# A change to a kernel

A Trainium2 kernel in raw Bass. Each change is traced through the code before it is run; then its result is given, and at the end why.

## The inputs

From the reference program:

~~~python
D_MODEL = 1024
BATCH = 1
SEQ = 512
DEPTH = 2
DEC_BATCH = 1
DEC_SEQ = 256
PAST_LEN = 128
HEAD_DIM = 64
N_ATT_HEADS = 8
N_KV_HEADS = 2
ATT_WIDTH = N_ATT_HEADS * HEAD_DIM
KV_WIDTH = N_KV_HEADS * HEAD_DIM
WINDOW = 128
BLOCK = 128
ROT_DIM = HEAD_DIM // 4
ROPE_THETA = 500000.0
MLSTM_WIDTH = D_MODEL - ATT_WIDTH
N_MLSTM_HEADS = 4
MLSTM_HEAD_DIM = MLSTM_WIDTH // N_MLSTM_HEADS
CHUNK = 128
CONV_WIDTH = 3
MIX_WIDTH = ATT_WIDTH + MLSTM_WIDTH
OFF_AQ = 0
OFF_AK = OFF_AQ + ATT_WIDTH
OFF_AV = OFF_AK + KV_WIDTH
OFF_MQ = OFF_AV + KV_WIDTH
OFF_MK = OFF_MQ + MLSTM_WIDTH
OFF_MV = OFF_MK + MLSTM_WIDTH
OFF_MO = OFF_MV + MLSTM_WIDTH
OFF_G = OFF_MO + MLSTM_WIDTH
N_GATE_COLS = 4 * N_MLSTM_HEADS
IN_WIDTH = OFF_G + N_GATE_COLS
N_MEM = 256
N_X_HEADS = 4
X_HEAD_DIM = D_MODEL // N_X_HEADS
N_EXPERTS = 16
N_GROUPS = 4
EXPERTS_PER_GROUP = N_EXPERTS // N_GROUPS
TOP_K = 2
D_FF_EXPERT = 512
MOE_BLOCK = 128
ALPHA = (2.0 * DEPTH) ** 0.25
BETA = (8.0 * DEPTH) ** -0.25
~~~

The reference program's inputs, by name, type and shape:

~~~text
x_prompt: float32 [1, 512, 1024]
x_sample: float32 [1, 256, 1024]
mem_prompt: float32 [1, 256, 1024]
mem_sample: float32 [1, 256, 1024]
w_in: float32 [2, 1024, 2832]
gate_bias: float32 [2, 16]
conv_w: float32 [2, 3, 1024]
conv_b: float32 [2, 1024]
attn_sink: float32 [2, 8]
attn_norm_g: float32 [2, 512]
mlstm_norm_g: float32 [2, 512]
w_out: float32 [2, 1024, 1024]
ln1_g: float32 [2, 1024]
ln1_b: float32 [2, 1024]
wq_mem: float32 [2, 1024, 1024]
wkv_mem: float32 [2, 1024, 2048]
wo_mem: float32 [2, 1024, 1024]
ln2_g: float32 [2, 1024]
ln2_b: float32 [2, 1024]
router_w: float32 [1024, 16]
router_bias: float32 [16]
w_gate: float32 [2, 16, 1024, 512]
w_up: float32 [2, 16, 1024, 512]
w_down: float32 [2, 16, 512, 1024]
ln3_g: float32 [2, 1024]
ln3_b: float32 [2, 1024]
~~~

## The kernel

This version passes the check below. Parts that the changes do not touch are left out, as marked.

~~~python
from contextlib import ExitStack
import numpy as np
import concourse.bass as bass
from concourse import mybir
F32 = mybir.dt.float32
F32R = mybir.dt.float32r
I32 = mybir.dt.int32
U32 = mybir.dt.uint32
ALU = mybir.AluOpType
ACT = mybir.ActivationFunctionType
AX = mybir.AxisListType
P = 128
DEPTH = 2
D = 1024
KD = D // P
SEQS = (512, 256)
T = sum(SEQS)
NC = T // P
# ... lines 19 to 25 left out
ATT = NH * HD
# ... lines 27 to 30 left out
HALF = ROT // 2
# ... lines 32 to 37 left out
XD = D // XH
NE = 16
GROUPS = 4
# ... lines 41 to 47 stand in the diff
FAR = 1.0e6
C_ID, C_STRICT, C_ONES, C_MASK = 0, 128, 256, 384
# ... lines 50 to 53 left out
C_FWD = C_SIN + NC * HALF
# ... lines 55 to 61 stand in the diff
SW_DIR = 1280
# ... lines 63 to 66 left out
Z_S, Z_PT = 0, GRP * 384
# ... lines 68 to 74 stand in the diff
    c[:, C_ONES:C_ONES + P] = 1.0
    c[:, C_MASK:C_MASK + P] = np.where(p[None, :] >= p[:, None], 0.0, NEG)
    c[:, C_MASK + 2 * P:C_MASK + 3 * P] = np.where(p[None, :] <= p[:, None], 0.0, NEG)
# ... lines 78 to 87 left out
    c[4:8, C_BWD] = 1.0
# ... lines 89 to 94 stand in the diff
          + [("v", c) for c in range(NC)] + [("o", c) for c in range(NC)])
# ... lines 96 to 99 left out
OUT_ORDER = ([("yt", c, 1) for c in range(4)] + [("wo", 0, 0), ("wo", 0, 1)] + [("yt", c, 1) for c in (4, 5)]
             + [("wo", c, h) for c in (1, 2) for h in range(2)] + [("mt", k) for k in range(KD)]
# ... lines 102 to 110 stand in the diff
    s = SEQ_OF[c]
    lo, hi = max(c - 1, BASE[s]), min(c + 1, BASE[s] + CHUNKS[s] - 1)
    return lo, hi - lo + 1, (lo - c + 1) * P
def tile_plan():
    place, used, turn = {}, [0] * 8, {}
    def add(key, banks):
        b = banks[turn.get(banks, 0) % len(banks)]
        turn[banks] = turn.get(banks, 0) + 1
        place[key] = (b, used[b])
        used[b] += 1
# ... lines 121 to 158 left out
    for key in OUT_ORDER:
        add(key, every)
    for keys in QUARTERS:
        for key in keys:
# ... lines 163 to 171 left out
    for i in range(12):
# ... lines 173 to 175 left out
        if i % 4 == 3:
            for m in range(4):
                add(("ox", i // 4, m), (3, 4))
            if i // 4:
                for c in (2 * (i // 4) - 2, 2 * (i // 4) - 1):
# ... lines 181 to 188 stand in the diff
            add(("xn", c, h), every)
    return place, before_experts
# ... lines 191 to 198 left out
UNIT = {name: n for n, (name, _) in enumerate(UNITS)}
AHEAD = SLOTS
assert DEPTH == 2 and [name for name, _ in UNITS[:AHEAD]] == ["kvg", "q", "mk"]
def build_program(nc, x_prompt, x_sample, mem_prompt, mem_sample, w_in, gate_bias, conv_w, conv_b, attn_sink,
# ... lines 203 to 210 stand in the diff
        def sem(name):
            s = ctx.enter_context(nc.semaphore(name))
            return s
        layer_sems = []
        def lsem(name):
            s = sem(name)
            layer_sems.append(s)
            return s
# ... lines 219 to 226 left out
        xT = xt_t[:, :].rearrange("p (k t) -> p k t", k=KD)
# ... lines 228 to 233 left out
        rrow = sb("running_max_rows", T)
        cst = sb("constants", C_ALL)
# ... lines 236 to 241 left out
        rbias = sb("router_bias_rows", NE)
        zn = sb("z_by_token", NC * 8)
# ... lines 244 to 249 stand in the diff
        one = cst[:, C_ONE:C_ONE + 1]
        def unit_view(name, cols, k=KD):
            s = UNIT[name] % SLOTS
            return ring[:, s * 4096:s * 4096 + k * cols].rearrange("p (k n) -> p k n", k=k)
# ... lines 254 to 284 left out
        xb = xt_t[:, 0:1024]
# ... lines 286 to 289 left out
        yb = xt_t[:, 3584:4608]
        zero_rows = y[:, NC - 1, ATT:D]
        r_at = [0]
        def rt(n, dt=F32):
            a = y_t[:, r_at[0]:r_at[0] + n]
# ... lines 295 to 310 stand in the diff
        router_loaded = sem("router_loaded")
        ahead = [sem(f"unit_loaded_ahead{n}") for n in range(AHEAD)]
        start_turned = sem("x_turned")
        start_left = sem("x_left_taken")
        start_right = sem("x_right_taken")
        zeros_made = sem("zeros_made")
        zeros_stored = sem("zeros_stored")
# ... lines 318 to 347 left out
        x_ready = lsem("x_ready")
# ... lines 349 to 357 stand in the diff
        d_loaded = lsem("down_weights_loaded")
        xT_filled = lsem("block_xT_filled")
# ... lines 360 to 373 left out
        y_stored = lsem("block_y_stored")
# ... lines 375 to 381 left out
        def tile_filled(eng, key):
            b, use = TILES[key]
            eng.wait_ge(filled[b], use + 1)
        def tile_drained(eng, key):
            b, use = TILES[key]
            eng.wait_ge(drained[b], use + 1)
        def bank_of(key):
            return banks[TILES[key][0]]
        def drain_sem(key):
            return drained[TILES[key][0]]
# ... lines 392 to 409 left out
        X_PARTS = ((0, 2), (2, 2), (4, 2))
# ... lines 411 to 417 stand in the diff
                load_ahead(sp, 0)
                sp.dma_start(rw_t[:, :].rearrange("p (k e) -> p k e", k=KD),
                             router_w.rearrange("(k p) e -> p k e", p=P)).then_inc(router_loaded, 16)
                sp.dma_start(rbias[:, :], router_bias.partition_broadcast(P)).then_inc(router_loaded, 16)
# ... lines 422 to 449 left out
        with nc.Fori(0, DEPTH) as l:
            with nc.Block() as block:
                @block.sync
                def _(sp):
# ... lines 454 to 469 left out
                    for n, (name, last) in enumerate(UNITS[AHEAD:], AHEAD):
                        load_unit(name, last, n)
# ... lines 472 to 497 stand in the diff
                    with sp.If(l < DEPTH - 1):
                        sp.wait_ge(ln_gained, 2)
                        sp.wait_ge(g_filled, n_blocks + 1)
                        sp.wait_ge(u_filled, n_blocks + 1)
                        sp.wait_ge(y_filled, 2 * n_blocks + 1)
# ... lines 503 to 509 left out
                def _(pool):
                    nc.gpsimd.memset(va[:, :, :, MD:MD + 1], 1.0).then_inc(ones_made, 1)
                    m = 0
                    for g, (h, s) in enumerate(ML_GROUPS):
                        for sc in range(CHUNKS[s]):
                            for d in range(2):
                                pool.wait_ge(d_exp, m + 1)
                                diag = dec[:, m // 2 % 2, d, 0:P] if d == 0 else dec[:, m // 2 % 2, d, sc * P:(sc + 1) * P]
                                sign = 1 if d == 0 else -1
# ... lines 519 to 533 stand in the diff
                    for c in range(NC):
# ... lines 535 to 545 stand in the diff
                    def step(ins):
                        steps[0] += 1
                        ins.then_inc(act_done, 1)
                        act.wait_ge(act_done, steps[0])
                    signals = {}
                    def own(sem_):
                        signals[sem_.name] = signals.get(sem_.name, 0) + 1
                        act.wait_ge(sem_, signals[sem_.name])
# ... lines 554 to 593 left out
                    def stream_tile(key):
# ... lines 595 to 603 left out
                        elif key[0] == "v":
                            tile_filled(act, key)
                            nc.scalar.activation(va[:, key[1], :, 0:MD], bank_of(key)[:, :].rearrange("p (h d) -> p h d", h=MH),
                                                 ACT.Copy).then_inc(drain_sem(key), 1)
                            tile_drained(act, key)
# ... lines 609 to 615 stand in the diff
# ... lines 616 to 657 left out
                            tile_drained(act, ("rb", g, 0))
                            tile_drained(act, ("rb", g, 1))
# ... lines 660 to 781 left out
                    nc.scalar.activation(xpt[:, 2 * hp:2 * hp + 2, :, P:2 * P],
                                         bank_of(key)[:, :].rearrange("p (h m t) -> p h m t", h=2, m=MC),
                                         ACT.Copy).then_inc(drain_sem(key), 1)
# ... lines 785 to 798 stand in the diff
                    load_ln(2, ln3_g, ln3_b)
                    act.wait_ge(ids_ready, 1)
                    n_blocks = act.value_load(r_nbi[0:1, 0:1], min_val=1, max_val=BLOCKS)
                    act.sem_inc(g_ready, 1)
                    act.sem_inc(yl_ready, 1)
# ... lines 804 to 812 left out
                    with act.Fori(0, n_blocks) as b:
# ... lines 814 to 822 left out
                        act.wait_ge(y_stored, 16 * b + 16)
                        act.wait_ge(y_filled, 2 * b + 2)
                        nc.scalar.activation(yb[:, 0:512], banks[5][:, :], ACT.Copy).then_inc(yl_ready, 1)
                        act.wait_ge(yl_ready, b + 2)
                        act.wait_ge(yr_ready, b + 2)
                        act.dma_start(slots_y.rearrange("(b p) d -> b p d", p=P)[b], yb).then_inc(y_stored, 16)
                    act.preload_act_table_set("natural_log_exp_and_others")
                    for c in range(NC + 1):
                        if c < NC:
# ... lines 832 to 843 left out
                def _(dve):
                    steps = [0]
                    def step(ins):
                        steps[0] += 1
                        ins.then_inc(dve_done, 1)
                        dve.wait_ge(dve_done, steps[0])
                    signals = {}
                    def own(sem_):
                        signals[sem_.name] = signals.get(sem_.name, 0) + 1
                        dve.wait_ge(sem_, signals[sem_.name])
# ... lines 854 to 1009 left out
                    for g in range(10):
                        if g < 8:
                            h, s = ML_GROUPS[g]
                            n = CHUNKS[s]
                            for sc in range(n):
                                key = ("st", g, sc)
                                tile_filled(dve, key)
                                for d in range(2):
                                    dve.wait_ge(d_masked, m + 1)
                                    lo, hi = (sc, n) if d == 0 else (0, sc + 1)
                                    ins = v.tensor_tensor(sw_at(g, d, n, sc, lo, hi), bank_of(key)[:, lo * P:hi * P],
# ... lines 1021 to 1046 left out
                        if g >= 2:
# ... lines 1048 to 1051 left out
                            for t in range(CHUNKS[s]):
                                o_ = y[:, BASE[s] + t, ATT + h * MD:ATT + (h + 1) * MD]
                                ins = v.scalar_tensor_tensor(out=o_, in0=hsc[:, gg % 2, t, :], scalar=st[:, b + t:b + t + 1],
# ... lines 1055 to 1057 left out
                    def ln_stats(i, c):
                        o = 40 + 2 * (i % 2)
                        b = st[:, 70:82]
                        v.bn_stats(b[:, 0:6], x[:, c, 0:512])
                        step(v.bn_stats(b[:, 6:12], x[:, c, 512:D]))
                        v.bn_aggr(st[:, o:o + 2], b).then_inc(ln_var, 1)
                        own(ln_var)
                    def ln_apply(i, c):
                        o = 40 + 2 * (i % 2)
                        dve.wait_ge(ln_rows_loaded[i // NC], 32)
                        dve.wait_ge(ln_rstd, i + 1)
                        step(v.scalar_tensor_tensor(out=x[:, c, :], in0=x[:, c, :], scalar=st[:, o:o + 1], in1=lng,
                                                    op0=ALU.subtract, op1=ALU.mult))
# ... lines 1071 to 1084 stand in the diff
                        ln_apply(i, c)
                    def low_quarter(q):
                        dve.wait_ge(w_hi, q + 1)
                        hi, low = quarter_parts(q)
                        v.tensor_tensor(low, quarter_raw(q), hi.bitcast(F32), ALU.subtract).then_inc(w_lo, 1)
# ... lines 1090 to 1123 left out
                    for i in range(12):
# ... lines 1125 to 1127 left out
                        if i % 4 == 3:
                            cp = i // 4
                            for mm in (1, 3):
                                key = ("ox", cp, mm)
                                tile_filled(dve, key)
                                v.tensor_copy(xT[:, 2 * mm:2 * mm + 2, cp * 256:(cp + 1) * 256],
                                              bank_of(key)[:, :].rearrange("p (k t) -> p k t", k=2)).then_inc(drain_sem(key), 1)
                                tile_drained(dve, key)
# ... lines 1136 to 1152 stand in the diff
                        vi = val.rearrange("p (g i) -> p g i", i=4).unsqueeze(3).broadcast_to(four)
                        vj = val.rearrange("p (g j) -> p g j", j=4).unsqueeze(2).broadcast_to(four)
                        tri = cst[:, C_TRI:C_TRI + 16].rearrange("p (i j) -> p i j", i=4).unsqueeze(1).broadcast_to(four)
                        v.tensor_tensor(b1, vj, vi, ALU.is_gt)
                        step(v.tensor_tensor(b2, vj, vi, ALU.is_equal))
# ... lines 1158 to 1217 stand in the diff
                    n_blocks = dve.value_load(r_nbi[0:1, 0:1], min_val=1, max_val=BLOCKS)
                    dve.sem_inc(h_done, 1)
                    dve.sem_inc(yr_ready, 1)
# ... lines 1221 to 1243 left out
                def _(pe):
                    def take(key):
                        b, use = TILES[key]
                        if use:
                            pe.wait_ge(drained[b], use)
                        return banks[b]
                    def done(ins, key):
                        ins.then_inc(filled[TILES[key][0]], 1)
# ... lines 1252 to 1262 left out
                    def product(key, n, lhs, rhs, ks=KD):
                        ps = take(key)
                        for k in range(ks):
                            ins = pe.matmul(ps[:, 0:n], lhs(k), rhs(k), start=(k == 0), stop=(k == ks - 1))
                        done(ins, key)
# ... lines 1268 to 1460 left out
                    def cross_scores(i):
# ... lines 1462 to 1465 left out
                        for h in range(2):
                            for k in range(2):
                                j = 2 * (2 * hp + h) + k
# ... lines 1469 to 1481 stand in the diff
                        if i + 2 < 12:
# ... lines 1483 to 1485 left out
                        if i % 4 == 3:
# ... lines 1487 to 1499 left out
                            if cp:
# ... lines 1501 to 1503 left out
                                cross_out(2 * cp - 1)
                    for m in range(4):
# ... lines 1506 to 1540 stand in the diff
                    pe.sem_inc(u_filled, 1)
                    pe.sem_inc(y_filled, 1)
# ... lines 1543 to 1604 left out
def kernel(**inputs):
# ... lines 1606 to 1608 left out
    arrays, args = {}, []
    for name in _INS:
        a = np.ascontiguousarray(inputs[name])
# ... lines 1612 to 1618 stand in the diff
    return tuple(r.results[0][f"out_{i}"] for i in range(2))
~~~

## The check

Each version is built for the chip and then run in the instruction-level simulator with its race detector on. The run must end, and the outputs must be finite and agree with the reference within bounds. A version can fail by a data race, a semaphore race, a deadlock, NaN or inf, wrong values, a read of memory that it has not written, or a refusal by the build. The simulator fills memory that was never written with NaN and refuses most reads of bytes that still belong to an earlier tile.

## Change 1, to the kernel above

~~~diff
--- before.py
+++ after.py
@@ -41,7 +41,10 @@
 EPG = NE // GROUPS
 FF = 512
 BLOCKS = (2 * T - NE) // P + NE
-XBLOCKS = BLOCKS + 1
+XBLOCKS = BLOCKS + 2
+EXPERT_ROWS = T
+EXPERT_BLOCKS = EXPERT_ROWS // P
+ID_COLS = 16
 ALPHA = (2.0 * DEPTH) ** 0.25
 NEG = -1e30
 SLOTS = 3
@@ -55,7 +58,9 @@
 C_BWD, C_EPS_LN, C_EPS_RMS, C_ONE = C_FWD + 1, C_FWD + 2, C_FWD + 3, C_FWD + 4
 C_STEP = C_FWD + 5
 C_IOTA = C_STEP + NC
-C_ALL = C_IOTA + XBLOCKS
+C_BASE = C_IOTA + XBLOCKS
+C_ALL = C_BASE + NE
+C_ROWS = C_ALL + NC * ID_COLS
 M_QT, M_KT, M_KV, M_CONV = 0, 3072, 3840, 5376
 M_V = M_CONV + 8 * T
 M_ALL = M_V + NC * MH * (MD + 1)
@@ -68,7 +73,7 @@
 Z_R, Z_H = 0, 1024
 Z_ALL = 3080
 def constants():
-    c = np.zeros((P, C_ALL), np.float32)
+    c = np.zeros((P, C_ROWS), np.float32)
     p = np.arange(P)
     c[:, C_ID:C_ID + P] = np.eye(P)
     c[:, C_STRICT:C_STRICT + P] = p[:, None] < p[None, :]
@@ -89,6 +94,9 @@
     c[:, C_EPS_LN], c[:, C_EPS_RMS], c[:, C_ONE] = 1e-5, 1e-6, 1.0
     c[:, C_STEP:C_STEP + NC] = P * np.arange(NC)
     c[:, C_IOTA:C_IOTA + XBLOCKS] = np.arange(XBLOCKS)
+    c[:, C_BASE:C_BASE + NE] = EXPERT_ROWS * np.arange(NE)
+    tokens = (p[:, None] + P * np.arange(NC)[None, :]).astype(np.int32)
+    c[:, C_ALL:] = np.repeat(tokens, ID_COLS, axis=1).view(np.float32)
     return c
 GROUP_ORDER = [(c, n) for c in range(NC) for n in range(NKV)]
 STREAM = ([("cv", 4 + j, s) for j in range(4) for s in range(2)] + [("cv", j, s) for j in range(4) for s in range(2)]
@@ -102,9 +110,9 @@
              + [("wo", c, h) for c in range(3, NC) for h in range(2)])
 QUARTERS = [[("km", 2 * q), ("km", 2 * q + 1)] for q in range(4)] + [[("vm", q, 0), ("vm", q, 1)] for q in range(4)]
 ROUTER_PARTS = ((0, 4), (4, 1), (5, 1))
-ROUTER_ORDER = ([("wx", 4, 0), ("wx", 4, 1)] + [("x3", c, h) for c in (0, 1) for h in range(2)] + [("wx", 5, 0), ("wx", 5, 1)]
-                + [("x3", c, h) for c in (2, 3) for h in range(2)] + [("rl", 0)]
-                + [("x3", 4, 0), ("x3", 4, 1), ("rl", 1), ("x3", 5, 0), ("x3", 5, 1), ("rl", 2), ("rt",)])
+ROUTER_ORDER = ([("wx", 4, 0), ("wx", 4, 1)] + [("x3", c, h) for c in range(4) for h in range(2)] + [("rl", 0), ("wx", 5, 0),
+                ("x3", 4, 0), ("x3", 4, 1), ("rl", 1), ("rk", 0), ("wx", 5, 1), ("rk", 1), ("x3", 5, 0), ("x3", 5, 1),
+                ("rl", 2), ("rk", 2)])
 def slot_tiles(i):
     return STREAM[STARTS[i]:STARTS[i + 1]] if 0 <= i < 12 else []
 def keys_of(c):
@@ -181,8 +189,7 @@
                     for h in range(2):
                         add(("wx", c, h), (5, 6, 7))
     for key in ROUTER_ORDER:
-        add(key, {"wx": (5, 6, 7), "x3": (0, 1, 2, 3), "rl": (4, 5, 6), "rt": (7,)}[key[0]])
-    add(("rank",), (5,))
+        add(key, {"wx": (5, 6, 7), "x3": (0, 1, 2), "rl": (4,), "rk": (3,)}[key[0]])
     before_experts = list(used)
     for c in range(NC):
         for h in range(2):
@@ -203,8 +210,9 @@
                   attn_norm_g, mlstm_norm_g, w_out, ln1_g, ln1_b, wq_mem, wkv_mem, wo_mem, ln2_g, ln2_b,
                   router_w, router_bias, w_gate, w_up, w_down, ln3_g, ln3_b, consts, y_prompt, y_sample,
                   stop_after=None):
-    slots_x = nc.dram_tensor("slots_x", [XBLOCKS * P, D], F32).ap()
-    slots_y = nc.dram_tensor("slots_y", [XBLOCKS * P, D], F32).ap()
+    x_rows = nc.dram_tensor("x_rows", [T, D], F32).ap()
+    slot_tokens = nc.dram_tensor("slot_tokens", [NE * EXPERT_ROWS, ID_COLS], F32).ap()
+    slots_y = nc.dram_tensor("slots_y", [BLOCKS * P, D], F32).ap()
     with ExitStack() as ctx:
         def sb(name, cols, dt=F32):
             return ctx.enter_context(nc.sbuf_tensor(name, [P, cols], dt))
@@ -244,6 +252,7 @@
         thr = sb("floor_by_token", NC * 8)
         cwb = sb("conv_taps", 32)
         st = sb("small", 120)
+        block_tokens = sb("block_tokens", ID_COLS)
         ident = cst[:, C_ID:C_ID + P]
         eps_ln = cst[:, C_EPS_LN:C_EPS_LN + 1]
         eps_rms = cst[:, C_EPS_RMS:C_EPS_RMS + 1]
@@ -295,16 +304,20 @@
             r_at[0] += n
             return a if dt == F32 else a.bitcast(dt)
         NS_ = NC * NE
-        r_s, r_sel, r_gs, r_m, r_w, r_t1, r_t2 = rt(NS_), rt(NS_), rt(24), rt(NS_), rt(NS_), rt(NS_), rt(NS_)
-        r_beat, r_beat2 = rt(384), rt(384)
+        r_s, r_sel, r_gs, r_m, r_w, r_t1 = rt(NS_), rt(NS_), rt(24), rt(NS_), rt(NS_), rt(NS_)
+        r_beat, r_beat2 = rt(256), rt(256)
         r_rank, r_gr, r_sum = rt(NS_), rt(24), rt(NC)
-        r_tot, r_cnt, r_nb, r_end, r_start, r_slot = rt(NS_), rt(NE), rt(NE), rt(NE), rt(NE), rt(NS_)
-        r_cmp, r_be, r_bei = rt(XBLOCKS * NE), rt(XBLOCKS), rt(XBLOCKS, I32)
+        r_before = rt(2 * NE)
+        r_nb, r_end, r_start, r_slot = rt(NE), rt(NE), rt(NE), rt(NS_)
+        r_cmp, r_cmp2 = rt(XBLOCKS * NE), rt(XBLOCKS * NE)
+        r_be, r_bei, r_first, r_row = rt(XBLOCKS), rt(XBLOCKS, I32), rt(XBLOCKS), rt(XBLOCKS, I32)
         r_nbi = rt(1, I32)
         r_slots, gw = rt(2 * NC), rt(2 * NC)
         slot_ids = rt(2 * NC, I32)
+        y_ids = rt(2 * NC, I32)
+        r_move = rt(NE)
+        tokens = rrow[:, 0:NC * ID_COLS].rearrange("p (c n) -> p c n", c=NC)
         gath = mix[:, 0:2 * NC * D].rearrange("p (a c d) -> p a c d", a=2, c=NC)
-        scattered = sem("slots_scattered")
         gathered = [sem(f"outputs_gathered{c}") for c in range(NC)]
         consts_loaded = sem("constants_loaded")
         x_in = [sem(f"x_loaded{i}") for i in range(3)]
@@ -349,9 +362,17 @@
         xm_ready = lsem("cross_max_ready")
         xe_ready = lsem("cross_exp_ready")
         xp_ready = lsem("cross_probs_ready")
+        sig_ready = lsem("router_exp_ready")
         mask_ready = lsem("expert_mask_ready")
+        ids_loaded = lsem("block_tokens_loaded")
+        tokens_loaded = lsem("token_numbers_loaded")
         slots_ready = lsem("slots_ready")
         ids_ready = lsem("block_experts_ready")
+        y_ids_ready = lsem("output_slots_ready")
+        scattered = lsem("slots_scattered")
+        x_saved = lsem("x_rows_saved")
+        gather_turn = lsem("block_gather_turn")
+        load_turn = lsem("block_tokens_turn")
         x_loaded = lsem("block_x_loaded")
         g_loaded = lsem("gate_weights_loaded")
         u_loaded = lsem("up_weights_loaded")
@@ -411,7 +432,7 @@
         with nc.Block() as start:
             @start.sync
             def _(sp):
-                sp.dma_start(cst[:, :], consts).then_inc(consts_loaded, 16)
+                sp.dma_start(cst[:, :], consts[:, 0:C_ALL]).then_inc(consts_loaded, 16)
                 xp_src = x_prompt[0].rearrange("(c p) d -> p c d", p=P)
                 for i, src in enumerate((xp_src[:, 0:2, :], xp_src[:, 2:4, :], x_sample[0].rearrange("(c p) d -> p c d", p=P))):
                     sp.dma_start(x[:, 2 * i:2 * i + 2, :], src).then_inc(x_in[i], 16)
@@ -472,26 +493,38 @@
                         if n == AHEAD + 1:
                             sp.wait_ge(zeros_made, 1)
                             with sp.If(l < 1):
-                                for slots in (slots_x, slots_y):
-                                    for h in range(2):
-                                        sp.dma_start(slots.rearrange("(b p) (h d) -> p b h d", p=P, h=2)[:, :, h, :],
-                                                     zero_rows.unsqueeze(1).broadcast_to([P, XBLOCKS, 512])).then_inc(zeros_stored, 16)
+                                each = NE * EXPERT_ROWS * ID_COLS // (P * 512)
+                                sp.dma_start(slot_tokens.rearrange("(p r) n -> p (r n)", p=P).rearrange("p (b n) -> p b n", b=each),
+                                             zero_rows.unsqueeze(1).broadcast_to([P, each, 512])).then_inc(zeros_stored, 16)
+                                for h in range(2):
+                                    sp.dma_start(slots_y.rearrange("(b p) d -> p b d", p=P)[:, :, 512 * h:512 * h + 512],
+                                                 zero_rows.unsqueeze(1).broadcast_to([P, BLOCKS, 512])).then_inc(zeros_stored, 16)
+                    tile_filled(sp, ("rb", 7, 1))
+                    sp.dma_start(rrow[:, 0:NC * ID_COLS], consts[:, C_ALL:C_ROWS]).then_inc(tokens_loaded, 16)
+                    for c in range(NC):
+                        sp.wait_ge(x_ready, NC + c + 1)
+                        sp.dma_start(x_rows[c * P:(c + 1) * P, :], x[:, c, :]).then_inc(x_saved, 16)
                     sp.wait_ge(ids_ready, 1)
                     n_blocks = sp.value_load(r_nbi[0:1, 0:1], min_val=1, max_val=BLOCKS)
                     tile_filled(sp, UNITS[-1][1])
-                    sp.wait_ge(scattered, l * (16 * 2 * NC) + 16 * 2 * NC)
-                    sp.dma_start(xb, slots_x[0:P, :]).then_inc(x_loaded, 16)
+                    sp.wait_ge(scattered, 16 * 2 * NC)
+                    by_block = slot_tokens.rearrange("(b p) n -> b p n", p=P)
+                    def load_tokens(at):
+                        row = sp.value_load(r_row[0:1, at], min_val=0, max_val=NE * EXPERT_BLOCKS - 1)
+                        sp.dma_start(block_tokens[:, :], by_block[row, :, :]).then_inc(ids_loaded, 16)
+                    load_tokens(slice(0, 1))
                     gs, us, ds = 2, 0, 1
                     with sp.Fori(0, n_blocks) as b:
                         e = sp.value_load(r_bei[0:1, bass.ds(b, 1)], min_val=0, max_val=NE - 1)
+                        sp.wait_ge(x_loaded, 16 * b + 16)
+                        sp.sem_inc(load_turn, 1)
+                        load_tokens(bass.ds(b + 1, 1))
                         wv = ring[:, gs * 4096:(gs + 1) * 4096].rearrange("p (k n) -> p k n", k=KD)
                         sp.wait_ge(g_filled, b + 1)
                         sp.dma_start(wv, w_gate[l, e].rearrange("(k p) n -> p k n", p=P)).then_inc(g_loaded, 16)
                         wv = ring[:, us * 4096:(us + 1) * 4096].rearrange("p (k n) -> p k n", k=KD)
                         sp.wait_ge(u_filled, b + 1)
                         sp.dma_start(wv, w_up[l, e].rearrange("(k p) n -> p k n", p=P)).then_inc(u_loaded, 16)
-                        sp.wait_ge(xT_filled, 2 * b + 2)
-                        sp.dma_start(xb, slots_x.rearrange("(b p) d -> b p d", p=P)[b + 1]).then_inc(x_loaded, 16)
                         wv = ring[:, ds * 4096:(ds + 1) * 4096].rearrange("p (k n) -> p k n", k=4)
                         sp.wait_ge(y_filled, 2 * b + 1)
                         sp.dma_start(wv, w_down[l, e].rearrange("(k p) n -> p k n", p=P)).then_inc(d_loaded, 16)
@@ -519,15 +552,30 @@
                                 nc.gpsimd.affine_select(out=diag, in_=diag, compare_op=ALU.is_ge, fill=0.0, base=0,
                                                         pattern=[[sign, P]], channel_multiplier=-sign).then_inc(d_masked, 1)
                                 m += 1
-                    pool.wait_ge(slots_ready, 1)
-                    pool.wait_ge(zeros_stored, 64)
-                    for a in range(2):
-                        for c in range(NC):
-                            nc.gpsimd.indirect_dma_start(
-                                slots_x[:, :], bass.IndirectOffsetOnAxis(ap=slot_ids[:, a * NC + c:a * NC + c + 1].bitcast(U32), axis=0),
-                                x[:, c, :], None).then_inc(scattered, 16)
+                    pool.wait_ge(zeros_stored, 48)
+                    pool.wait_ge(tokens_loaded, 16)
+                    for g, (c0, n) in enumerate(ROUTER_PARTS):
+                        pool.wait_ge(slots_ready, g + 1)
+                        for c in range(c0, c0 + n):
+                            for a in range(2):
+                                nc.gpsimd.indirect_dma_start(
+                                    slot_tokens[:, :], bass.IndirectOffsetOnAxis(ap=slot_ids[:, a * NC + c:a * NC + c + 1].bitcast(U32), axis=0),
+                                    tokens[:, c, :], None).then_inc(scattered, 16)
                     pool.wait_ge(ids_ready, 1)
                     n_blocks = pool.value_load(r_nbi[0:1, 0:1], min_val=1, max_val=BLOCKS)
+                    def gather_block():
+                        nc.gpsimd.indirect_dma_start(
+                            xb, None, x_rows[:, :],
+                            bass.IndirectOffsetOnAxis(ap=block_tokens[:, 0:1].bitcast(U32), axis=0)).then_inc(x_loaded, 16)
+                    pool.wait_ge(x_saved, 16 * NC)
+                    pool.wait_ge(ids_loaded, 16)
+                    gather_block()
+                    with pool.Fori(0, n_blocks) as b:
+                        pool.wait_ge(xT_filled, 2 * b + 2)
+                        pool.wait_ge(ids_loaded, 16 * b + 32)
+                        pool.sem_inc(gather_turn, 1)
+                        gather_block()
+                    pool.wait_ge(y_ids_ready, 1)
                     pool.wait_ge(y_stored, 16 * n_blocks + 16)
                     pool.sem_inc(all_stored, 1)
                     pool.wait_ge(all_stored, 1)
@@ -535,11 +583,16 @@
                         for a in range(2):
                             nc.gpsimd.indirect_dma_start(
                                 gath[:, a, c, :], None, slots_y[:, :],
-                                bass.IndirectOffsetOnAxis(ap=slot_ids[:, a * NC + c:a * NC + c + 1].bitcast(U32), axis=0)).then_inc(gathered[c], 16)
+                                bass.IndirectOffsetOnAxis(ap=y_ids[:, a * NC + c:a * NC + c + 1].bitcast(U32), axis=0)).then_inc(gathered[c], 16)
                     pool.wait_ge(ln_rows_loaded[2], 32)
                     for c in range(NC):
                         pool.wait_ge(ln_scaled, c + 1)
                         nc.gpsimd.tensor_tensor(x[:, c, :], x[:, c, :], lnb, ALU.add).then_inc(x_out, 1)
+                    for c in range(NC):
+                        pool.wait_ge(gathered[c], l * 32 + 32)
+                    pool.sem_inc(gather_turn, 1)
+                    for s in (scattered, x_loaded):
+                        nc.gpsimd.dma_reset(range(s.num, s.num + 1))
                 @block.scalar
                 def _(act):
                     steps = [0]
@@ -609,7 +662,7 @@
                         else:
                             tile_filled(act, key)
                             if key[1] == NC - 1:
-                                act.wait_ge(zeros_stored, 64)
+                                act.wait_ge(zeros_stored, 48)
                             nc.scalar.activation(y[:, key[1], ATT:D], bank_of(key)[:, :], ACT.Exp, scale=-1.0).then_inc(drain_sem(key), 1)
                             tile_drained(act, key)
                     def square_of(c):
@@ -785,14 +838,14 @@
                     tile_drained(act, key)
                     cross_tail(2)
                     for key in ROUTER_ORDER:
-                        if key[0] == "wx" and key[2] == 0:
+                        if key[0] == "wx" and key[2] == 1:
                             ln_scale(xl + key[1])
                         elif key[0] == "x3":
                             drain_turned(key, key[1], key[2])
                         elif key[0] == "rl":
                             c0, n = ROUTER_PARTS[key[1]]
                             tile_filled(act, key)
-                            nc.scalar.activation(rrow[0:NE, c0 * P:(c0 + n) * P], bank_of(key)[0:NE, 0:n * P], ACT.Exp,
+                            nc.scalar.activation(r_s[:, c0 * NE:(c0 + n) * NE], bank_of(key)[:, 0:n * NE], ACT.Exp,
                                                  scale=-1.0).then_inc(drain_sem(key), 1)
                             tile_drained(act, key)
                     act.wait_ge(x_ready, 2 * NC)
@@ -1071,14 +1124,16 @@
                         v.scalar_tensor_tensor(out=x[:, c, :], in0=x[:, c, :], scalar=st[:, o + 1:o + 2], in1=lnb,
                                                op0=ALU.mult, op1=ALU.add).then_inc(x_ready, 1)
                         own(x_ready)
+                    def residual_half(c, name, h):
+                        key = (name, c, h)
+                        tile_filled(dve, key)
+                        xh = x[:, c, 512 * h:512 * h + 512]
+                        v.scalar_tensor_tensor(out=xh, in0=xh, scalar=ALPHA, in1=bank_of(key)[:, :],
+                                               op0=ALU.mult, op1=ALU.add).then_inc(drain_sem(key), 1)
+                        tile_drained(dve, key)
                     def residual_ln(i, c, name):
                         for h in range(2):
-                            key = (name, c, h)
-                            tile_filled(dve, key)
-                            xh = x[:, c, 512 * h:512 * h + 512]
-                            v.scalar_tensor_tensor(out=xh, in0=xh, scalar=ALPHA, in1=bank_of(key)[:, :],
-                                                   op0=ALU.mult, op1=ALU.add).then_inc(drain_sem(key), 1)
-                            tile_drained(dve, key)
+                            residual_half(c, name, h)
                         tile_drained(dve, (name, c, 0))
                         tile_drained(dve, (name, c, 1))
                         ln_stats(i, c)
@@ -1136,17 +1191,12 @@
                             if cp:
                                 for c in (2 * cp - 2, 2 * cp - 1):
                                     residual_ln(NC + c, c, "wx")
-                    for c in (4, 5):
-                        residual_ln(NC + c, c, "wx")
-                    tile_filled(dve, ("rt",))
-                    v.tensor_scalar(r_s, bank_of(("rt",))[:, 0:NS_], 1.0, None, ALU.add).then_inc(drain_sem(("rt",)), 1)
-                    tile_drained(dve, ("rt",))
-                    step(v.reciprocal(r_s, r_s))
-                    def by_chunk(a):
-                        return a.rearrange("p (c e) -> p c e", c=NC)
-                    def to_chunks(a):
-                        return a.unsqueeze(1).broadcast_to([P, NC, NE])
-                    step(v.tensor_tensor(by_chunk(r_sel), by_chunk(r_s), to_chunks(rbias[:, :]), ALU.add))
+                    def part(a, c0, n, w=NE):
+                        return a[:, c0 * w:(c0 + n) * w]
+                    def by_chunk(a, n):
+                        return a.rearrange("p (c e) -> p c e", c=n)
+                    def to_chunks(a, n):
+                        return a.unsqueeze(1).broadcast_to([P, n, NE])
                     def ranks(val, n, out):
                         b1, b2 = (a[:, 0:n * 16].rearrange("p (g i j) -> p g i j", i=4, j=4) for a in (r_beat, r_beat2))
                         four = [P, n, 4, 4]
@@ -1158,60 +1208,105 @@
                         step(v.tensor_tensor(b2, b2, tri, ALU.mult))
                         step(v.tensor_tensor(b1, b1, b2, ALU.add))
                         step(v.tensor_reduce(out, b1, AX.X, ALU.add))
-                    ranks(r_sel, 24, r_rank)
-                    step(v.tensor_scalar(r_m, r_rank, 1.5, None, ALU.is_lt))
-                    step(v.tensor_tensor(r_t1, r_m, r_sel, ALU.mult))
-                    step(v.tensor_reduce(r_gs, r_t1.rearrange("p (g i) -> p g i", i=4), AX.X, ALU.add))
-                    ranks(r_gs, NC, r_gr)
-                    step(v.tensor_scalar(r_gr, r_gr, 0.5, None, ALU.is_lt))
-                    m_ = r_m.rearrange("p (g i) -> p g i", i=4)
-                    v.tensor_tensor(m_, m_, r_gr.unsqueeze(2).broadcast_to([P, 24, 4]), ALU.mult).then_inc(mask_ready, 1)
-                    own(mask_ready)
-                    dve.wait_ge(mask_ready, 1)
-                    key = ("rank",)
-                    tile_filled(dve, key)
-                    v.tensor_copy(r_slot, bank_of(key)[:, 0:NS_])
-                    v.tensor_copy(r_tot, bank_of(key)[:, NS_:2 * NS_]).then_inc(drain_sem(key), 1)
-                    tile_drained(dve, key)
-                    step(v.memset(r_cnt, 0.0))
-                    tile_drained(dve, key)
-                    for c in range(NC):
-                        sl = slice(c * NE, (c + 1) * NE)
-                        step(v.tensor_tensor(r_slot[:, sl], r_slot[:, sl], r_cnt, ALU.add))
-                        step(v.tensor_tensor(r_cnt, r_cnt, r_tot[:, sl], ALU.add))
+                    def choose(g):
+                        c0, n = ROUTER_PARTS[g]
+                        s_, sel, m_, rank = (part(a, c0, n) for a in (r_s, r_sel, r_m, r_rank))
+                        gs_, gr_ = part(r_gs, c0, n, GROUPS), part(r_gr, c0, n, GROUPS)
+                        t1 = r_t1[:, 0:n * NE]
+                        tile_drained(dve, ("rl", g))
+                        step(v.tensor_scalar(s_, s_, 1.0, None, ALU.add))
+                        step(v.reciprocal(s_, s_))
+                        step(v.tensor_tensor(by_chunk(sel, n), by_chunk(s_, n), to_chunks(rbias[:, :], n), ALU.add))
+                        ranks(sel, n * GROUPS, rank)
+                        step(v.scalar_tensor_tensor(out=t1, in0=rank, scalar=1.5, in1=sel, op0=ALU.is_lt, op1=ALU.mult))
+                        step(v.tensor_reduce(gs_, t1.rearrange("p (g i) -> p g i", i=4), AX.X, ALU.add))
+                        ranks(gs_, n, gr_)
+                        step(v.tensor_scalar(gr_, gr_, 0.5, None, ALU.is_lt))
+                        if g:
+                            before = r_before[:, 0:NE]
+                            if g == 1:
+                                v.tensor_reduce(before, part(r_m, 0, 4).rearrange("p (c e) -> p e c", c=4), AX.X, ALU.add)
+                            else:
+                                v.tensor_tensor(r_before[:, NE:2 * NE], before, part(r_m, 4, 1), ALU.add)
+                        v.scalar_tensor_tensor(out=m_.rearrange("p (g i) -> p g i", i=4), in0=rank.rearrange("p (g i) -> p g i", i=4),
+                                               scalar=1.5, in1=gr_.unsqueeze(2).broadcast_to([P, n * GROUPS, EPG]),
+                                               op0=ALU.is_lt, op1=ALU.mult).then_inc(mask_ready, 1)
+                        own(mask_ready)
+                    def place(g):
+                        c0, n = ROUTER_PARTS[g]
+                        key = ("rk", g)
+                        slot, m_, t1 = part(r_slot, c0, n), part(r_m, c0, n), r_t1[:, 0:n * NE]
+                        sa, sb_ = r_slots[:, c0:c0 + n], r_slots[:, NC + c0:NC + c0 + n]
+                        tile_filled(dve, key)
+                        if g == 2:
+                            v.tensor_copy(r_end, bank_of(key)[:, NE:2 * NE])
+                        v.tensor_tensor(by_chunk(slot, n), by_chunk(bank_of(key)[:, 0:n * NE], n),
+                                        to_chunks(cst[:, C_BASE:C_BASE + NE], n), ALU.add).then_inc(drain_sem(key), 1)
+                        tile_drained(dve, key)
+                        step(v.tensor_tensor(t1, slot, m_, ALU.mult))
+                        step(v.tensor_reduce(sb_, by_chunk(t1, n), AX.X, ALU.max))
+                        v.tensor_copy(slot_ids[:, NC + c0:NC + c0 + n], sb_)
+                        step(v.scalar_tensor_tensor(out=t1, in0=slot, scalar=FAR, in1=m_, op0=ALU.subtract, op1=ALU.mult))
+                        step(v.tensor_reduce(sa, by_chunk(t1, n), AX.X, ALU.min))
+                        step(v.tensor_scalar(sa, sa, FAR, None, ALU.add))
+                        v.tensor_copy(slot_ids[:, c0:c0 + n], sa).then_inc(slots_ready, 1)
+                        own(slots_ready)
+                    residual_ln(NC + 4, 4, "wx")
+                    choose(0)
+                    residual_half(5, "wx", 0)
+                    choose(1)
+                    place(0)
+                    residual_half(5, "wx", 1)
+                    tile_drained(dve, ("wx", 5, 0))
+                    tile_drained(dve, ("wx", 5, 1))
+                    ln_stats(NC + 5, 5)
+                    ln_apply(NC + 5, 5)
+                    place(1)
+                    choose(2)
+                    place(2)
                     cmp_ = r_cmp[:, 0:NE * NC].rearrange("p (e j) -> p e j", e=NE)
-                    step(v.tensor_tensor(cmp_, r_cnt.unsqueeze(2).broadcast_to([P, NE, NC]),
+                    step(v.tensor_tensor(cmp_, r_end.unsqueeze(2).broadcast_to([P, NE, NC]),
                                          cst[:, C_STEP:C_STEP + NC].unsqueeze(1).broadcast_to([P, NE, NC]), ALU.is_gt))
                     step(v.tensor_reduce(r_nb, cmp_, AX.X, ALU.add))
                     step(v.tensor_tensor_scan(r_end, cst[:, C_ONES:C_ONES + NE], r_nb, 0.0, ALU.mult, ALU.add))
                     step(v.tensor_tensor(r_start, r_end, r_nb, ALU.subtract))
-                    step(v.tensor_scalar(r_start, r_start, float(P), None, ALU.mult))
-                    step(v.tensor_tensor(by_chunk(r_slot), by_chunk(r_slot), to_chunks(r_start), ALU.add))
-                    sa, sb_ = r_slots[:, 0:NC], r_slots[:, NC:2 * NC]
-                    step(v.tensor_tensor(r_t1, r_slot, r_m, ALU.mult))
-                    step(v.tensor_reduce(sb_, by_chunk(r_t1), AX.X, ALU.max))
-                    step(v.tensor_scalar(r_t1, r_slot, FAR, None, ALU.subtract))
-                    step(v.tensor_tensor(r_t1, r_t1, r_m, ALU.mult))
-                    step(v.tensor_scalar(r_t1, r_t1, FAR, None, ALU.add))
-                    step(v.tensor_reduce(sa, by_chunk(r_t1), AX.X, ALU.min))
-                    v.tensor_copy(slot_ids, r_slots).then_inc(slots_ready, 1)
-                    cmp_ = r_cmp[:, :].rearrange("p (b e) -> p b e", e=NE)
+                    cmp_, cmp2 = (a[:, :].rearrange("p (b e) -> p b e", e=NE) for a in (r_cmp, r_cmp2))
                     shape = [P, XBLOCKS, NE]
-                    step(v.tensor_tensor(cmp_, cst[:, C_IOTA:C_IOTA + XBLOCKS].unsqueeze(2).broadcast_to(shape),
-                                         r_end.unsqueeze(1).broadcast_to(shape), ALU.is_ge))
-                    step(v.tensor_reduce(r_be, cmp_, AX.X, ALU.add))
-                    v.tensor_scalar(r_bei, r_be, float(NE - 1), None, ALU.min)
+                    block = cst[:, C_IOTA:C_IOTA + XBLOCKS]
+                    v.tensor_tensor(cmp_, block.unsqueeze(2).broadcast_to(shape), r_end.unsqueeze(1).broadcast_to(shape), ALU.is_ge)
+                    step(v.tensor_tensor(cmp2, block.unsqueeze(2).broadcast_to(shape),
+                                         r_start.unsqueeze(1).broadcast_to(shape), ALU.is_ge))
+                    v.tensor_reduce(r_be, cmp_, AX.X, ALU.add)
+                    step(v.tensor_tensor(cmp2, cmp2, r_start.unsqueeze(1).broadcast_to(shape), ALU.mult))
+                    v.tensor_scalar(r_be, r_be, float(NE - 1), None, ALU.min)
+                    step(v.tensor_reduce(r_first, cmp2, AX.X, ALU.max))
+                    step(v.tensor_tensor(r_first, block, r_first, ALU.subtract))
+                    step(v.tensor_scalar(r_first, r_first, float(EXPERT_BLOCKS - 1), None, ALU.min))
+                    v.tensor_copy(r_bei, r_be)
+                    v.scalar_tensor_tensor(out=r_row, in0=r_be, scalar=float(EXPERT_BLOCKS), in1=r_first, op0=ALU.mult, op1=ALU.add)
                     v.tensor_copy(r_nbi, r_end[:, NE - 1:NE]).then_inc(ids_ready, 1)
                     own(ids_ready)
+                    sa, sb_ = r_slots[:, 0:NC], r_slots[:, NC:2 * NC]
+                    step(v.scalar_tensor_tensor(out=r_move, in0=r_start, scalar=float(P), in1=cst[:, C_BASE:C_BASE + NE],
+                                                op0=ALU.mult, op1=ALU.subtract))
+                    step(v.tensor_tensor(by_chunk(r_slot, NC), by_chunk(r_slot, NC), to_chunks(r_move, NC), ALU.add))
+                    step(v.tensor_tensor(r_t1, r_slot, r_m, ALU.mult))
+                    step(v.tensor_reduce(sb_, by_chunk(r_t1, NC), AX.X, ALU.max))
+                    v.tensor_copy(y_ids[:, NC:2 * NC], sb_)
+                    step(v.scalar_tensor_tensor(out=r_t1, in0=r_slot, scalar=FAR, in1=r_m, op0=ALU.subtract, op1=ALU.mult))
+                    step(v.tensor_reduce(sa, by_chunk(r_t1, NC), AX.X, ALU.min))
+                    step(v.tensor_scalar(sa, sa, FAR, None, ALU.add))
+                    v.tensor_copy(y_ids[:, 0:NC], sa).then_inc(y_ids_ready, 1)
+                    own(y_ids_ready)
                     step(v.tensor_tensor(r_w, r_s, r_m, ALU.mult))
-                    step(v.tensor_reduce(r_sum, by_chunk(r_w), AX.X, ALU.add))
+                    step(v.tensor_reduce(r_sum, by_chunk(r_w, NC), AX.X, ALU.add))
                     step(v.reciprocal(r_sum, r_sum))
-                    step(v.tensor_tensor(by_chunk(r_w), by_chunk(r_w), r_sum.unsqueeze(2).broadcast_to([P, NC, NE]), ALU.mult))
+                    step(v.tensor_tensor(by_chunk(r_w, NC), by_chunk(r_w, NC), r_sum.unsqueeze(2).broadcast_to([P, NC, NE]), ALU.mult))
                     for a, s_ in ((0, sa), (1, sb_)):
-                        step(v.tensor_tensor(by_chunk(r_t1), by_chunk(r_slot), s_.unsqueeze(2).broadcast_to([P, NC, NE]), ALU.is_equal))
+                        step(v.tensor_tensor(by_chunk(r_t1, NC), by_chunk(r_slot, NC), s_.unsqueeze(2).broadcast_to([P, NC, NE]), ALU.is_equal))
                         step(v.tensor_tensor(r_t1, r_t1, r_w, ALU.mult))
-                        step(v.tensor_reduce(gw[:, a * NC:(a + 1) * NC], by_chunk(r_t1), AX.X, ALU.add))
-                    dve.wait_ge(scattered, l * (16 * 2 * NC) + 16 * 2 * NC)
+                        step(v.tensor_reduce(gw[:, a * NC:(a + 1) * NC], by_chunk(r_t1, NC), AX.X, ALU.add))
+                    dve.wait_ge(x_saved, 16 * NC)
                     for c in range(NC):
                         step(v.tensor_scalar(x[:, c, :], x[:, c, :], ALPHA, None, ALU.mult))
                     dve.wait_ge(ids_ready, 1)
@@ -1469,13 +1564,15 @@
                                 ins = pe.matmul(ps[:, h * NMEM:(h + 1) * NMEM], qx[:, j, c * P:(c + 1) * P],
                                                 km[:, j, mo:mo + NMEM], start=(k == 0), stop=(k == 1))
                         done(ins, key)
+                    w2 = [unit_view("wx0", 512), unit_view("wx1", 512)]
+                    def cross_half(c, h):
+                        product(("wx", c, h), 512, lambda k: xT[:, k, c * P:(c + 1) * P], lambda k: w2[h][:, k, :])
                     def cross_out(c):
                         if c == 0:
                             unit_ready("wx0")
                             unit_ready("wx1")
-                        w2 = [unit_view("wx0", 512), unit_view("wx1", 512)]
                         for h in range(2):
-                            product(("wx", c, h), 512, lambda k: xT[:, k, c * P:(c + 1) * P], lambda k: w2[h][:, k, :])
+                            cross_half(c, h)
                     cross_scores(0)
                     cross_scores(1)
                     for i in range(12):
@@ -1506,35 +1603,46 @@
                         tile_drained(pe, ("ox", 2, m))
                     pe.wait_ge(router_loaded, 32)
                     rw = rw_t[:, :].rearrange("p (k e) -> p k e", k=KD)
+                    strict, ones = cst[:, C_STRICT:C_STRICT + P], cst[:, C_ONES:C_ONES + P]
+                    def mask(c):
+                        return r_m[:, c * NE:(c + 1) * NE]
                     for key in ROUTER_ORDER:
                         if key[0] == "wx":
-                            if key[2] == 0:
-                                cross_out(key[1])
+                            cross_half(key[1], key[2])
                         elif key[0] == "x3":
                             _, c, h = key
                             pe.wait_ge(x_ready, NC + c + 1)
                             turn4(key, lambda k: x[:, c, (4 * h + k) * P:(4 * h + k + 1) * P])
                         elif key[0] == "rl":
                             c0, n = ROUTER_PARTS[key[1]]
+                            ps = take(key)
                             for c in range(c0, c0 + n):
                                 for h in range(2):
                                     tile_drained(pe, ("x3", c, h))
-                            ps = take(key)
-                            for k in range(KD):
-                                ins = pe.matmul(ps[0:NE, 0:n * P], rw[:, k, :], xT[:, k, c0 * P:(c0 + n) * P],
-                                                start=(k == 0), stop=(k == KD - 1))
+                                for k in range(KD):
+                                    ins = pe.matmul(ps[:, (c - c0) * NE:(c - c0 + 1) * NE], xT[:, k, c * P:(c + 1) * P], rw[:, k, :],
+                                                    start=(k == 0), stop=(k == KD - 1))
                             done(ins, key)
                         else:
-                            for i in range(3):
-                                tile_drained(pe, ("rl", i))
+                            g = key[1]
+                            c0, n = ROUTER_PARTS[g]
+                            pe.wait_ge(mask_ready, g + 1)
                             ps = take(key)
-                            for c in range(NC):
-                                ins = pe.transpose(ps[:, c * NE:(c + 1) * NE], rrow[0:NE, c * P:(c + 1) * P], ident[0:NE, 0:NE])
+                            for c in range(c0, c0 + n):
+                                out = ps[:, (c - c0) * NE:(c - c0 + 1) * NE]
+                                if g == 0:
+                                    ins = pe.matmul(out, strict, mask(c), start=True, stop=(c == 0))
+                                    for q in range(c):
+                                        ins = pe.matmul(out, ones, mask(q), start=False, stop=(q == c - 1))
+                                else:
+                                    before = r_before[:, (g - 1) * NE:g * NE]
+                                    pe.matmul(out, strict, mask(c), start=True, stop=False)
+                                    ins = pe.matmul(out, ones, before, start=False, stop=True)
+                            if g == 2:
+                                out = ps[:, NE:2 * NE]
+                                pe.matmul(out, ones, before, start=True, stop=False)
+                                ins = pe.matmul(out, ones, mask(NC - 1), start=False, stop=True)
                             done(ins, key)
-                    pe.wait_ge(mask_ready, 1)
-                    ps = take(("rank",))
-                    pe.matmul(ps[:, 0:NS_], cst[:, C_STRICT:C_STRICT + P], r_m, start=True, stop=True)
-                    done(pe.matmul(ps[:, NS_:2 * NS_], cst[:, C_ONES:C_ONES + P], r_m, start=True, stop=True), ("rank",))
                     pe.wait_ge(ids_ready, 1)
                     n_blocks = pe.value_load(r_nbi[0:1, 0:1], min_val=1, max_val=BLOCKS)
                     pe.sem_inc(g_filled, 1)
@@ -1612,7 +1720,7 @@
         arrays[f"in_{name}"] = a
         args.append(nc.dram_tensor(f"in_{name}", a.shape, mybir.dt.from_np(a.dtype), kind="ExternalInput").ap())
     arrays["in_consts"] = constants()
-    args.append(nc.dram_tensor("in_consts", [P, C_ALL], F32, kind="ExternalInput").ap())
+    args.append(nc.dram_tensor("in_consts", [P, C_ROWS], F32, kind="ExternalInput").ap())
     outs = [nc.dram_tensor(f"out_{i}", [1, n, D], F32, kind="ExternalOutput").ap() for i, n in enumerate(SEQS)]
     build_program(nc, *args, *outs)
     r = _run(nc, [arrays], core_ids=[0])
~~~

### Trace

1. The hunks, in order.
- Constants: `XBLOCKS` becomes 29 (`BLOCKS` = (1536−16)//128+16 = 27); `EXPERT_ROWS` 768, `EXPERT_BLOCKS` 6, `C_BASE`, and token numbers in `C_ALL:C_ROWS`.
- `ROUTER_ORDER` is reordered; banks are wx 5-7, x3 0-2, rl 4, rk 3.
- DRAM: `x_rows`, `slot_tokens` [12288,16], `slots_y` of 27 blocks; SBUF `block_tokens`.
- Router scratch in `y_t` is laid out anew; `tokens` aliases `rrow[:, 0:96]`.
- New layer semaphores; `scattered` becomes one; `sig_ready` is unused.
- Sync: three zeroing DMAs, token load, `x_rows` saves, `load_tokens`.
- Pool: scatters per part, `gather_block`, `y_ids`, `dma_reset` of `scattered` and `x_loaded`.
- Scalar: wait 48, `ln_scale` at half 1, Exp into `r_s`.
- Vector: `residual_half`, `choose`, `place`, block tables.
- Tensor: `cross_half`, token-major `rl`, `rk`; the host shape follows.

2. Zeroing. `each` = 12288·16/65536 = 3, which is 1536 columns per partition. Three DMAs give 48, and both waits say 48.

3. Can the new order deadlock? Tensor order: wx40, wx41, x3 0-3, rl0, wx50, x3 4, rl1, rk0, wx51, rk1, x3 5, rl2, rk2. Vector `choose(0)` needs rl0, which follows chunk 4's normalisation and Scalar's drains of x3 0-3. `choose(1)` needs rl1, which precedes rk0. `place(0)` needs rk0, which needs `mask_ready` 1. `take(("rk",1))` needs bank 3 drained by `place(0)`, which precedes `residual_half(5,"wx",1)`. `ln_scale(xl+5)` sits in Scalar's order between rl1 and x3 5, fed by `ln_stats(NC+5,5)`. rk2 needs `place(1)` and `choose(2)`, both earlier on Vector. No cycle appears. The body of `ln_scale` is left out.

4. PSUM groups. In rk0 each chunk's group (start, then up to 3 accumulations) ends before the next start. The Trainium skill, "PSUM — Partial Sum Buffer", states that a first matmul clears bits and leaves data, so finished columns survive. rk2 writes columns 0:16 and then 16:32 in two groups, one after the other. Bank 3 is read by Vector only and bank 4 by Scalar only, under `tile_filled`; earlier ox tiles are covered by `take`.

5. Ranks by hand. For chunk 2: strict·mask(2) + ones·mask(0) + ones·mask(1). For g=1, `before` sums masks 0-3; for g=2 it adds mask 4. `before` keeps the slice 16:32 when the total is formed with `mask(5)`, so `r_end` holds counts over all 768 tokens. A slot is 768e + rank with rank ≤ 767, inside 12288 rows. `r_before` has no step of its own but precedes the instruction that signals `mask_ready`; `own(mask_ready)` orders the later Vector read. `r_beat` needs 16·16 = 256 columns and has 256.

6. Block tables. With experts of 2, 0 and 1 blocks, `r_end` = 2,2,3 and `r_start` = 0,2,2. Block 2 counts two ends, so the expert is 2, the largest start is 2 and the offset is 0; block 1 gives expert 0, offset 1. Past the last block the minima clamp the row to at most 15·6+5 = 95. `load_tokens(b+1)` reaches index 27 at most, below 29. Output slots are 128·start + rank, matching block b in `slots_y`. The arithmetic holds.

7. Same-engine orders on Vector. `tensor_reduce(r_be…)` is followed by a stepped instruction before the `min` reads it; the `min` is followed by three steps before `r_bei` and `r_row`. In `place`, the copy out of `sb_` has steps behind it before `slots_ready`. Each read has a wait between it and its writer.

8. Scalar's new write to `r_s`, which lies in `y_t`. Could an earlier Vector read race it? `r_s` is read after `tile_drained(dve, ("rl", g))`, and the three parts are disjoint columns 0:64, 64:80, 80:96. Vector's `r_w` read comes after all three. The last earlier use of these `y_t` bytes is left out. Scratch totals about 2,400 columns, small against `y`.

9. `tokens` in `rrow`. The load waits for `tile_filled(sp, ("rb",7,1))`, and Pool waits `tokens_loaded` 16. The code that reads and writes `rrow` in the mLSTM section is left out, as is the next layer's first write, so only the intent of the wait is visible: Tensor's last rb tile has been filled.

10. `x_rows` and `x`. Each save waits for `x_ready` NC+c+1 = 7…12. The Vector scaling by `ALPHA` waits `x_saved` 96, the full count, and so does Pool before the first gather. The removed `dve.wait_ge(scattered…)` guarded reads of `x` that no longer exist. `slot_ids` is not rewritten after `place`, since `y_ids` takes the output slots; `r_slots` is touched only by Vector.

11. Does the first gather into `xb` overrun `xT`? `xb` is `xt_t[:, 0:1024]`, read by rl2. Pool has waited `ids_ready`, raised after `place(2)` saw rk2 filled. The Trainium skill, "TensorE: Matmul & The Clock Gate", says matmuls complete in program order, so rl2 has ended.

12. The loop by hand. Sync waits `scattered` 192 (12 DMAs), then loads tokens 0 (`ids_loaded` 16). Pool gathers (`x_loaded` 16). Trip 0: Sync waits `x_loaded` 16 and reloads `block_tokens` (32); Pool waits `xT_filled` 2 and `ids_loaded` 32, then gathers (32). Trip b: Sync waits 16b+16, Pool waits 16b+32. Only one DMA per semaphore is in flight, as each is issued after the other's full count. Can gather b+1 confuse Tensor's wait on `x_loaded`? It follows `xT_filled` 2b+2, which the removed Sync load also waited on. Tensor's loop is left out.

13. The last trip. With n blocks, n+1 gathers raise `x_loaded` to 16n+16. The highest printed wait is Sync's at b = n−1: 16n. The last gather is never awaited on printed lines, and the consumers of block b need only 16b+16. Pool's tail waits `gathered[c]` to l·32+32, then runs `dma_reset` on `x_loaded`. The Trainium skill, "DMA: Bandwidth & Descriptors", states that only the full count says a DMA has landed; its strongly ordered increments cover earlier writes per engine, and both gathers span 128 partitions on the software path, so in practice the later `gathered` counts trail the extra gather. That covers writes engine by engine but names no wait on `x_loaded`. What `dma_reset` does the Trainium skill does not say. The passing code also left a final load of `xb` unawaited on printed lines, so lines that are left out decide this.

14. Padding rows hold token 0 from the zeroing, or valid tokens from layer 0, so every gather index lies in 0…767 and is written.

15. Weighing. No deadlock, range error or wrong index follows from steps 2 to 12. The riskiest new access is the reload of `block_tokens`, closed by `sp.wait_ge(x_loaded, 16 * b + 16)` and `pool.wait_ge(ids_loaded, 16 * b + 32)`. The open point is step 13: the reset of `x_loaded` against the last gather's increment and Sync's waits, which would show as a semaphore race; the `rrow` reuse ranks next as a possible data race. Neither is established by the printed lines, so a pass is forecast, narrowly.

Verdict before the run: it passes the check (chance of passing: 55 in 100).

### Result

The version passed the check.

## Why change 1 passed

A near version failed with a semaphore race:

~~~text
SemaphoreRace: Pool (I-6833) drains, which waits for semaphore $177 slots_scattered to reach 384, the software DGE's count for the DMAs it queued on it, but the semaphore is at 192 after being decremented or cleared without a dma_reset: on hardware Pool is still waiting (dma_reset the semaphore before clearing it).
~~~

From that version to this one (the hunks that bear on the fault; 9 others are left out):

~~~diff
--- before.py
+++ after.py
@@ -577,9 +584,14 @@
                             nc.gpsimd.indirect_dma_start(
                                 gath[:, a, c, :], None, slots_y[:, :],
-                                bass.IndirectOffsetOnAxis(ap=slot_ids[:, a * NC + c:a * NC + c + 1].bitcast(U32), axis=0)).then_inc(gathered[c], 16)
+                                bass.IndirectOffsetOnAxis(ap=y_ids[:, a * NC + c:a * NC + c + 1].bitcast(U32), axis=0)).then_inc(gathered[c], 16)
                     pool.wait_ge(ln_rows_loaded[2], 32)
                     for c in range(NC):
                         pool.wait_ge(ln_scaled, c + 1)
                         nc.gpsimd.tensor_tensor(x[:, c, :], x[:, c, :], lnb, ALU.add).then_inc(x_out, 1)
+                    for c in range(NC):
+                        pool.wait_ge(gathered[c], l * 32 + 32)
+                    pool.sem_inc(gather_turn, 1)
+                    for s in (scattered, x_loaded):
+                        nc.gpsimd.dma_reset(range(s.num, s.num + 1))
                 @block.scalar
                 def _(act):
~~~

The easiest place to break was moving `scattered` from a running count to a layer semaphore, `scattered = lsem("slots_scattered")`. Pool queues 12 scatters per layer on it, 12·16 = 192. In the near version Pool's drain (I-6833) waited for 384, which is likely two layers of 192, while the semaphore stood at 192 after being cleared. The rule, as the message puts it, is to `dma_reset` a semaphore that carries software-DGE DMAs before clearing it; here, where the next layer queues such DMAs on it again, Pool's drain otherwise keeps waiting on hardware.

The passing version ends Pool's layer with `for s in (scattered, x_loaded): nc.gpsimd.dma_reset(range(s.num, s.num + 1))`, after `pool.wait_ge(gathered[c], l * 32 + 32)`. The near version lacks these lines. `x_loaded` likely needs the reset for the same reason, since `gather_block` now raises it from Pool; the message names only `slots_scattered`. The earlier kernel was protected because `scattered` was a plain `sem` with waits of `l * (16 * 2 * NC) + 16 * 2 * NC`, and `x_loaded` was raised from Sync. `gathered[c]` keeps that cumulative form. The clearing code is left out, and the simulator pass settles nothing about the chip.

The trace in hindsight. Partly the wrong cause: step 13 treated `dma_reset` as the hazard, whereas the near run shows it is the line that prevents the race on `scattered`, a risk that no step tested. Steps 3 to 12 carried the pass. Step 8 is right in "Scratch totals about 2,400 columns": the `rt` calls sum to 672 + 512 + 48 + 6 + 32 + 64 + 928 + 116 + 1 + 48 = 2,427 with `r_slot` counted among the seven 96-column arrays, so the figure stands. Steps 3, 8, 9, 12 and 13 rested on left-out lines. The result settles the doubts on `x_loaded` and `rrow` for the simulator only.

To carry over. When a change makes a semaphore that GpSimd-issued DMAs increment into one cleared per layer, or moves a cleared semaphore's DMAs onto GpSimd, check that Pool runs `dma_reset` on it before the clear.
